# Final residual, squared-norm and output scaling in the expert stage: last token block worked in two column halves, vector order rearranged

A Trainium2 kernel in raw Bass, reviewed for correctness before it was run.

## The reference

~~~python
import jax, jax.numpy as jnp
from jax import lax
import numpy as np
D_MODEL = 1024
BATCH = 1
SEQ = 512
DEPTH = 1
CHUNK = 64
Q_BLOCK = 128
EPS = 1e-6
D_MIX = D_MODEL
SB_WIDTH = D_MIX // 2
SB_HEADS = 8
SB_HEAD_DIM = SB_WIDTH // SB_HEADS
GLA_WIDTH = D_MIX - SB_WIDTH
GLA_HEADS = 4
GLA_DV = GLA_WIDTH // GLA_HEADS
GLA_DK = GLA_DV // 2
GLA_KEY_WIDTH = GLA_HEADS * GLA_DK
GLA_GATE_RANK = 16
GLA_GATE_TAU = 16.0
IN_SIZES = (SB_WIDTH, SB_WIDTH, SB_WIDTH,
            GLA_KEY_WIDTH, GLA_KEY_WIDTH, GLA_WIDTH,
            GLA_GATE_RANK,
            GLA_WIDTH)
D_IN_PROJ = SB_WIDTH * 3 + GLA_KEY_WIDTH * 2 + GLA_WIDTH + GLA_GATE_RANK + GLA_WIDTH
PEER_HEADS = 8
PEER_N_KEYS = 128
PEER_N_EXPERTS = PEER_N_KEYS * PEER_N_KEYS
PEER_QUERY_DIM = 256
PEER_HALF = PEER_QUERY_DIM // 2
PEER_TOPK = 16
PEER_TOKEN_BLOCK = 128
kernel_name = "hybrid_sb_gla_peer_adaln_block"
def _rms(x):
    x32 = x.astype(jnp.float32)
    return (x32 * lax.rsqrt(jnp.mean(x32 * x32, axis=-1, keepdims=True) + EPS)).astype(x.dtype)
def _split_cols(t, sizes):
    outs, start = [], 0
    for s in sizes:
        outs.append(t[..., start:start + s])
        start += s
    return outs
def _heads(t, n_heads):
    b, s, _ = t.shape
    return t.reshape(b, s, n_heads, -1).transpose(0, 2, 1, 3)
def _merge_heads(t):
    b, n, s, d = t.shape
    return t.transpose(0, 2, 1, 3).reshape(b, s, n * d)
def stick_breaking_attention(q, k, v):
    b, h, s, dh = q.shape
    scale = dh ** -0.5
    n_blocks = s // Q_BLOCK
    key_pos = jnp.arange(s)
    def block(i):
        start = i * Q_BLOCK
        qb = lax.dynamic_slice_in_dim(q, start, Q_BLOCK, axis=2)
        z = jnp.einsum('bhtd,bhsd->bhts', qb, k).astype(jnp.float32) * scale
        q_pos = start + jnp.arange(Q_BLOCK)
        causal = key_pos[None, :] < q_pos[:, None]
        log_beta = jax.nn.log_sigmoid(z)
        log_keep = jnp.where(causal, jax.nn.log_sigmoid(-z), 0.0)
        suffix = lax.cumsum(log_keep, axis=3, reverse=True) - log_keep
        w = jnp.where(causal, jnp.exp(log_beta + suffix), 0.0)
        return jnp.einsum('bhts,bhsd->bhtd', w.astype(v.dtype), v)
    out = lax.map(block, jnp.arange(n_blocks))
    return out.transpose(1, 2, 0, 3, 4).reshape(b, h, s, dh)
def gla_chunked(q, k, v, log_a):
    b, h, s, dk = q.shape
    dv = v.shape[-1]
    n_chunks = s // CHUNK
    def to_chunks(t):
        return t.reshape(b, h, n_chunks, CHUNK, t.shape[-1]).transpose(2, 0, 1, 3, 4)
    qc, kc, vc, gc = (to_chunks(t) for t in (q * (dk ** -0.5), k, v, log_a))
    tri = jnp.tril(jnp.ones((CHUNK, CHUNK), dtype=bool))
    def step(state, inp):
        qi, ki, vi, gi = inp
        bcum = jnp.cumsum(gi.astype(jnp.float32), axis=2)
        b_last = bcum[:, :, -1:, :]
        diff = bcum[:, :, :, None, :] - bcum[:, :, None, :, :]
        decay = jnp.exp(jnp.where(tri[:, :, None], diff, -jnp.inf))
        scores = jnp.einsum('bhtd,bhsd,bhtsd->bhts', qi.astype(jnp.float32), ki.astype(jnp.float32), decay)
        o_intra = jnp.einsum('bhts,bhsv->bhtv', scores, vi.astype(jnp.float32))
        o_inter = jnp.einsum('bhtd,bhdv->bhtv', qi.astype(jnp.float32) * jnp.exp(bcum), state)
        k_dec = ki.astype(jnp.float32) * jnp.exp(b_last - bcum)
        new_state = state * jnp.exp(b_last[:, :, 0, :])[..., None] + jnp.einsum('bhsd,bhsv->bhdv', k_dec, vi.astype(jnp.float32))
        return new_state, o_intra + o_inter
    s0 = jnp.zeros((b, h, dk, dv), jnp.float32)
    _, out = lax.scan(step, s0, (qc, kc, vc, gc))
    return out.transpose(1, 2, 0, 3, 4).reshape(b, h, s, dv).astype(v.dtype)
def _head_rms(t, gain, n_heads):
    b, s, w = t.shape
    return _rms(t.reshape(b, s, n_heads, w // n_heads)).reshape(b, s, w) * gain
def peer_layer(h, w_q, keys_a, keys_b, expert_u, expert_v):
    t_tot, d = h.shape
    q = (h @ w_q).reshape(t_tot, PEER_HEADS, PEER_QUERY_DIM)
    q1, q2 = q[..., :PEER_HALF], q[..., PEER_HALF:]
    s1 = jnp.einsum('thd,hkd->thk', q1, keys_a)
    s2 = jnp.einsum('thd,hkd->thk', q2, keys_b)
    v1, i1 = lax.top_k(s1, PEER_TOPK)
    v2, i2 = lax.top_k(s2, PEER_TOPK)
    cand_s = (v1[..., :, None] + v2[..., None, :]).reshape(t_tot, PEER_HEADS, PEER_TOPK * PEER_TOPK)
    cand_i = (i1[..., :, None] * PEER_N_KEYS + i2[..., None, :]).reshape(t_tot, PEER_HEADS, PEER_TOPK * PEER_TOPK)
    top_s, pos = lax.top_k(cand_s, PEER_TOPK)
    idx = jnp.take_along_axis(cand_i, pos, axis=-1)
    gates = jax.nn.softmax(top_s.astype(jnp.float32), axis=-1).astype(h.dtype)
    n_blocks = t_tot // PEER_TOKEN_BLOCK
    def block(args):
        hb, ib, gb = args
        u = expert_u[ib]
        act = jax.nn.gelu(jnp.einsum('td,thkd->thk', hb, u), approximate=False)
        vv = expert_v[ib]
        return jnp.einsum('thk,thkd->td', gb * act, vv)
    out = lax.map(block, (h.reshape(n_blocks, PEER_TOKEN_BLOCK, d),
                          idx.reshape(n_blocks, PEER_TOKEN_BLOCK, PEER_HEADS, PEER_TOPK),
                          gates.reshape(n_blocks, PEER_TOKEN_BLOCK, PEER_HEADS, PEER_TOPK)))
    return out.reshape(t_tot, d)
def setup_inputs(seed: int = 0) -> dict:
    key = jax.random.key(seed)
    ks = jax.random.split(key, 16)
    d = D_MODEL
    nrm = jax.random.normal
    return {
        "x": nrm(ks[0], (BATCH, SEQ, d), jnp.float32),
        "c": nrm(ks[1], (BATCH, d), jnp.float32),
        "w_ada": nrm(ks[2], (DEPTH, d, 6 * d), jnp.float32) * (0.5 * d ** -0.5),
        "b_ada": nrm(ks[3], (DEPTH, 6 * d), jnp.float32) * 0.05,
        "w_in": nrm(ks[4], (DEPTH, d, D_IN_PROJ), jnp.float32) * d ** -0.5,
        "w_gla_gate_up": nrm(ks[5], (DEPTH, GLA_GATE_RANK, GLA_KEY_WIDTH), jnp.float32) * GLA_GATE_RANK ** -0.5,
        "b_gla_gate": nrm(ks[6], (DEPTH, GLA_KEY_WIDTH), jnp.float32) * 0.1,
        "g_sb_norm": 1.0 + 0.02 * nrm(ks[7], (DEPTH, SB_WIDTH), jnp.float32),
        "g_gla_norm": 1.0 + 0.02 * nrm(ks[8], (DEPTH, GLA_WIDTH), jnp.float32),
        "w_out": nrm(ks[9], (DEPTH, D_MIX, d), jnp.float32) * D_MIX ** -0.5,
        "w_peer_q": nrm(ks[10], (DEPTH, d, PEER_HEADS * PEER_QUERY_DIM), jnp.float32) * d ** -0.5,
        "peer_keys_a": nrm(ks[11], (DEPTH, PEER_HEADS, PEER_N_KEYS, PEER_HALF), jnp.float32) * PEER_HALF ** -0.5,
        "peer_keys_b": nrm(ks[12], (DEPTH, PEER_HEADS, PEER_N_KEYS, PEER_HALF), jnp.float32) * PEER_HALF ** -0.5,
        "peer_u": nrm(ks[13], (DEPTH, PEER_N_EXPERTS, d), jnp.float32) * d ** -0.5,
        "peer_v": nrm(ks[14], (DEPTH, PEER_N_EXPERTS, d), jnp.float32) * PEER_HEADS ** -0.5,
        "g_final": 1.0 + 0.02 * nrm(ks[15], (d,), jnp.float32),
    }
def reference(x, c, w_ada, b_ada, w_in, w_gla_gate_up, b_gla_gate, g_sb_norm, g_gla_norm,
              w_out, w_peer_q, peer_keys_a, peer_keys_b, peer_u, peer_v, g_final):
    b, s, d = x.shape
    c_act = jax.nn.silu(c)
    for l in range(DEPTH):
        mod = (c_act @ w_ada[l] + b_ada[l])[:, None, :]
        shift1, scale1, gate1, shift2, scale2, gate2 = _split_cols(mod, (d,) * 6)
        h = _rms(x) * (1.0 + scale1) + shift1
        proj = h @ w_in[l]
        sb_q, sb_k, sb_v, g_q, g_k, g_v, g_lr, g_r = _split_cols(proj, IN_SIZES)
        sb_out = stick_breaking_attention(_heads(sb_q, SB_HEADS), _heads(sb_k, SB_HEADS), _heads(sb_v, SB_HEADS))
        sb_out = _head_rms(_merge_heads(sb_out), g_sb_norm[l], SB_HEADS)
        log_a = jax.nn.log_sigmoid((g_lr @ w_gla_gate_up[l] + b_gla_gate[l]).astype(jnp.float32)) / GLA_GATE_TAU
        gla_out = gla_chunked(_heads(g_q, GLA_HEADS), _heads(g_k, GLA_HEADS), _heads(g_v, GLA_HEADS),
                              _heads(log_a, GLA_HEADS))
        gla_out = _head_rms(_merge_heads(gla_out), g_gla_norm[l], GLA_HEADS) * jax.nn.silu(g_r)
        mixed = jnp.concatenate([sb_out, gla_out], axis=-1) @ w_out[l]
        x = x + gate1 * mixed
        h2 = _rms(x) * (1.0 + scale2) + shift2
        y = peer_layer(h2.reshape(b * s, d), w_peer_q[l], peer_keys_a[l], peer_keys_b[l], peer_u[l], peer_v[l])
        x = x + gate2 * y.reshape(b, s, d)
    return _rms(x) * g_final
_drawn_inputs = setup_inputs
def setup_inputs(seed=0):
    import zlib
    import numpy as np
    out = dict(_drawn_inputs(seed))
    spreads = {}
    factors = {'b_gla_gate': 6.65,
     'g_sb_norm': 125.22,
     'g_gla_norm': 196.848,
     'g_final': 23.561,
     'w_peer_q': 8.0,
     'peer_keys_a': 8.0,
     'peer_keys_b': 8.0,
     'peer_u': 8.0,
     'peer_v': 8.0}
    for name, (base, spread) in spreads.items():
        noise = np.random.default_rng([zlib.crc32(name.encode()), seed]).standard_normal(out[name].shape)
        drawn = base * np.exp(spread * noise) if base else spread * noise
        out[name] = __import__('jax').numpy.asarray(drawn.astype(out[name].dtype))
    for name, factor in factors.items():
        out[name] = (out[name] * factor).astype(out[name].dtype)
    return out
~~~

## The kernel before

This version passed the check below.

Parts that the change does not touch are left out, as marked.

~~~python
from contextlib import ExitStack
import concourse.bass as bass
from concourse import mybir
from concourse.bass import ds
F32 = mybir.dt.float32
F32R = mybir.dt.float32r
BF16 = mybir.dt.bfloat16
U32 = mybir.dt.uint32
I32 = mybir.dt.int32
ALU = mybir.AluOpType
ACT = mybir.ActivationFunctionType
AX = mybir.AxisListType
P = 128
D, T = 1024, 512
KD = D // P
TB = T // P
EPS = 1e-6
SB_HEADS, SB_DH = 8, 64
GLA_HEADS, GLA_DK, GLA_DV, GLA_CHUNK, GLA_RANK, GLA_TAU = 4, 64, 128, 64, 16, 16.0
GLA_PAIRS = GLA_HEADS // 2
N_CHUNKS = T // GLA_CHUNK
PEER_HEADS, N_KEYS, TOPK = 8, 128, 16
SBQ, SBK, GLQ, GLK, GLR, N_PROJ = 0, 4, 8, 10, 12, 16
FRONT_PROJ = GLR
NEG = -3.0e38
MASKED = -1.0e30
CONSTS = 11
FILLS = 4
PAIR_ROWS = [(a, TOPK // (a + 1)) for a in range(TOPK)]
PAIR_START = [sum(n for _, n in PAIR_ROWS[:a]) for a in range(TOPK)]
N_PAIRS = sum(n for _, n in PAIR_ROWS)
PLACE_BITS = 14
N_EXPERTS = N_KEYS * N_KEYS
assert N_EXPERTS == 1 << PLACE_BITS and N_PAIRS << PLACE_BITS < 1 << 24
NEAR = TOPK // 2
NEAR_PAIRS = sum(NEAR // (a + 1) for a in range(NEAR))
PAIR_PARTS = [*((a, 1, 0, NEAR // (a + 1)) for a in range(4)), (4, 4, 0, 1),
              *((a, 1, NEAR // (a + 1), TOPK // (a + 1) - NEAR // (a + 1)) for a in range(5)), (5, 3, 1, 1), (8, 8, 0, 1)]
PICKS = PEER_HEADS * TOPK
G_TOK = 32
G_CELLS = N_EXPERTS * G_TOK
ROW_TOK = P
DENSE = T - ROW_TOK
DENSE_TILES = DENSE // P
G_TILES = DENSE // G_TOK
LOOSE_TILES = 2
LOOSE = LOOSE_TILES * P
SPREADS = LOOSE_TILES * TOPK
TURN_START = [0, 6, 16, 26, 36, 46, 56, 66, 80]
GATED, HOT_END = 121, 110
ROW_PACE = [(10, 0), (24, 9), (56, 20), (80, 26), (128, 57), (248, PICKS)]
SPREAD_AT, SPREAD_PACE, SPREAD_REST = 13, 13.2, 1
# ... lines 53 to 57 left out
ROW_BLOCK = [next(b for b in range(2 * N_KEYS) if rows_by(b + 1) > q) for q in range(PICKS)]
# ... lines 59 to 68 left out
class Projections:
    PAIR = 2
    def __init__(self, nc, ctx, io):
        sb = lambda n, d: ctx.enter_context(nc.sbuf_tensor(n, [P, KD, P], d))
        sem = lambda n: ctx.enter_context(nc.semaphore(n))
# ... lines 74 to 106 left out
def front_stage(nc, io, keep, t16, v8, gx, proj):
    with ExitStack() as ctx:
        sb = lambda n, s, d=F32: ctx.enter_context(nc.sbuf_tensor(n, s, d))
        pb = lambda n, s: ctx.enter_context(nc.psum_tensor(n, s, F32))
        spent = keep["spent"]
        def sem(n):
            spent.append(ctx.enter_context(nc.semaphore(n)))
            return spent[-1]
        xT, mod, h_hi, h_lo = keep["xT"], keep["mod"], keep["h_hi"], keep["h_lo"]
        TURNS, PAIR = FRONT_PROJ // 2, proj.PAIR
        N_ADA, HALF = 3 * KD, KD // 2
        PER_TURN = [3, 2, 3, 2, 3]
        first_of = [KD + sum(PER_TURN[:j]) for j in range(TURNS)]
        BY_TURN = [range(first_of[j], first_of[j + 1]) for j in range(TURNS - 1)]
        BY_VALUE = dict(zip((KD, KD + 2, KD + 4), range(first_of[TURNS - 1], N_ADA)))
# ... lines 122 to 125 left out
        AR, VR, XQ = 4, 4, 4
# ... lines 127 to 159 left out
        N_VAL = 2 * KD
# ... lines 161 to 437 left out
class LinearOperands:
    SCALAR_STEPS, VECTOR_STEPS = 8, 8 + 4 * GLA_PAIRS
    def __init__(self, nc, ctx, t16, gx):
        sb = lambda n, s: ctx.enter_context(nc.sbuf_tensor(n, s, F32, side="right"))
        sem = lambda n: ctx.enter_context(nc.semaphore(n))
# ... lines 443 to 478 left out
    def vector_step(self, dve, n):
        view = lambda tile, p: tile[:, p].rearrange("p (c t) -> p c t", c=N_CHUNKS)
        C = GLA_CHUNK
# ... lines 482 to 513 left out
def stick_breaking(nc, io, keep, t16, v8, catT, operands, proj, blank, g_dram):
    with ExitStack() as ctx:
        sb = lambda n, s, d=F32: ctx.enter_context(nc.sbuf_tensor(n, s, d))
        pb = lambda n, s: ctx.enter_context(nc.psum_tensor(n, s, F32))
        sem = lambda n: ctx.enter_context(nc.semaphore(n))
        ND, IN_FLIGHT, LAG = SB_HEADS // 2 * TB, TB, 2
        BESIDE, PARTS = N_PROJ - FRONT_PROJ, 4
# ... lines 521 to 535 left out
        SCALAR_AT = [1, 2, 3, 8, 8, 9, 9, 10]
        VECTOR_AT = [4, 4, 5, 5, 6, 6, 7, 7, 11, 11, 12, 12, 13, 13, 14, 14]
# ... lines 538 to 551 left out
        def _(pe):
# ... lines 553 to 577 left out
            def outputs(p):
# ... lines 579 to 581 left out
                for s in range(TB):
                    for e in range(2):
                        h = 2 * p + e
                        last = pe.matmul(ps_o[64 * e:64 * e + 64, s * P:T], v8[:, 0, s, h * 64:h * 64 + 64],
                                         w[s][:, p % copies(s), e], start=(s == 0), stop=(s == TB - 1))
                last.then_inc(o_done, 1)
            def beside(d):
                c, part = FRONT_PROJ + d // PARTS, d % PARTS
# ... lines 590 to 607 left out
        def _(act):
            def weights(d):
                p, s = place(d)
                act.wait_ge(suffix_done, d + 1)
                if p >= copies(s):
                    act.wait_ge(o_done, p - copies(s) + 1)
                act.activation(w[s][:, p % copies(s)], scores_of(s), ACT.Exp).then_inc(w_done, 1)
            act.preload_act_table_set("natural_log_exp_and_others")
            for d in range(ND + LAG):
                if d < ND:
# ... lines 618 to 623 left out
                    act.wait_ge(mag_done, d + 1)
                    act.activation(x, x, ACT.Exp, scale=-1.0).then_inc(ez_done, 1)
                    act.wait_ge(ez_done, d + 1)
                    act.activation(x, x, ACT.Ln, bias=1.0).then_inc(lz_done, 1)
                if d >= LAG:
                    weights(d - LAG)
# ... lines 630 to 639 left out
        def _(dve):
            def keep_outputs(p):
                dve.wait_ge(o_done, p + 1)
                dve.tensor_copy(catT[:, p], ps_o[:]).then_inc(o_kept, 1)
            for d in range(ND):
# ... lines 645 to 647 left out
                dve.wait_ge(lz_done, d + 1)
                dve.scalar_tensor_tensor(x, scores_of(s), 0.0, x, ALU.max, ALU.add).then_inc(soft_done, 1)
                dve.wait_ge(soft_done, d + 1)
                if p >= copies(s):
# ... lines 652 to 667 left out
def gated_linear(nc, io, keep, t16, v8, catT, operands):
    with ExitStack() as ctx:
        sb = lambda n, s, d=F32: ctx.enter_context(nc.sbuf_tensor(n, s, d))
        pb = lambda n, s: ctx.enter_context(nc.psum_tensor(n, s, F32))
        sem = lambda n: ctx.enter_context(nc.semaphore(n))
        C, NC = GLA_CHUNK, N_CHUNKS
# ... lines 674 to 702 left out
        def _(act):
            for c in range(TB):
                act.activation(sq[:, c], catT[:, c], ACT.Square).then_inc(sq_done, 1)
            for c in range(TB):
                act.wait_ge(sum_done, c + 1)
                act.activation(rstd[:, c], ps_u[c % 2][:], ACT.Ln, bias=keep["eps"][:], scale=1.0 / SB_DH).then_inc(ln_done, 1)
            for c in range(TB):
                act.wait_ge(ln_done, c + 1)
                act.activation(rstd[:, c], rstd[:, c], ACT.Exp, scale=-0.5).then_inc(rstd_done, 1)
            act.activation(t16[:, GLR:GLR + 4], t16[:, GLR:GLR + 4], ACT.Silu)
            act.preload_act_table_set("natural_log_exp_and_others")
        @block.vector
        def _(dve):
# ... lines 716 to 719 left out
            for h in range(GLA_HEADS):
                dve.wait_ge(s_done, h // 2 * 2 + 2)
                src = ps_o[h][:].rearrange("p (b t) -> p b t", b=TB)
                m = causal[:].rearrange("p (o t) -> p o t", o=1).broadcast_to([P, TB, P])
                dve.tensor_tensor(sc[:, h], src, m, ALU.mult).then_inc(sc_done, 1)
            for c in range(NC - 1):
                dve.wait_ge(u_done, GLA_HEADS * (c + 1))
# ... lines 727 to 730 left out
                for p in range(GLA_PAIRS):
# ... lines 732 to 734 left out
                    else:
                        dve.scalar_tensor_tensor(new, old, carry[:, p, c:c + 1], u, ALU.mult, ALU.add).then_inc(st_done, 1)
                if 1 <= c <= TB:
                    n = c - 1
                    dve.wait_ge(rstd_done, n + 1)
                    dve.scalar_tensor_tensor(catT[:, n], catT[:, n], keep["gains"][:, n:n + 1], rstd[:, n], ALU.mult, ALU.mult)
            for h in range(GLA_HEADS):
                dve.wait_ge(o_done, h // 2 * 2 + 2)
                dve.tensor_copy(t16[:, SBQ + h], ps_o[h][:])
        @block.tensor
        def _(pe):
            def head_sums(c):
                pe.wait_ge(sq_done, c + 1)
                if c >= 2:
                    pe.wait_ge(ln_done, c - 1)
                pe.matmul(ps_u[c % 2][:], keep["pair_ones"][:], sq[:, c], start=True, stop=True).then_inc(sum_done, 1)
            for p in range(GLA_PAIRS):
# ... lines 752 to 766 left out
            chunk_scores(1)
            pe.wait_ge(ln_done, TB)
            pe.wait_ge(kt_done, GLA_PAIRS)
            def update(c):
# ... lines 771 to 779 left out
            for c in range(NC):
# ... lines 781 to 788 left out
                if c >= 1:
                    pe.wait_ge(st_done, GLA_PAIRS * c)
                    for h in range(GLA_HEADS):
# ... lines 792 to 794 left out
                        if c == NC - 1:
                            last.then_inc(o_done, 1)
                        elif h >= GLA_HEADS - 2:
                            last.then_inc(inter, 1)
def mixer_back(nc, io, keep, t16, v8, gx, catT, query, up):
    with ExitStack() as ctx:
        sb = lambda n, s, d=F32: ctx.enter_context(nc.sbuf_tensor(n, s, d))
        pb = lambda n, s: ctx.enter_context(nc.psum_tensor(n, s, F32))
        sem = lambda n: ctx.enter_context(nc.semaphore(n))
        xT, mod, gains = keep["xT"], keep["mod"], keep["gains"]
        h_hi, h_lo = keep["h_hi"], keep["h_lo"]
        WS = 3
        NG = KD - TB
        FIRST_QUERY_AT = (KD - 3, KD - 2)
# ... lines 809 to 840 left out
        def _(act):
# ... lines 842 to 850 left out
            for c in range(2, NG):
                act.activation(sq[:, c], one(TB + c), ACT.Square).then_inc(sq_rest, 1)
            for c in range(NG):
                act.wait_ge(sum_done, c + 1)
                act.activation(rstd[:, c], ps_s[c][:], ACT.Ln, bias=keep["eps"][:], scale=1.0 / GLA_DV).then_inc(ln_done, 1)
                act.wait_ge(ln_done, c + 1)
                act.activation(rstd[:, c], rstd[:, c], ACT.Exp, scale=-0.5).then_inc(rstd_done, 1)
                if c == 0:
                    act.copy(cat_hi[:, 2:4], catT[:, 2:4]).then_inc(chi, 2)
# ... lines 860 to 863 left out
            for n in range(KD):
                if n + 2 < KD:
                    w_high(n + 2)
                act.wait_ge(x_done, n + 1)
                if n >= 2:
                    act.wait_ge(added, n - 1)
                else:
                    act.wait_ge(sum_done, NG)
                act.activation(sq[:, n % 2], xT[:, n], ACT.Square).then_inc(sq2_done, 1)
                if n in FIRST_QUERY_AT:
                    s = FIRST_QUERY_AT.index(n)
# ... lines 875 to 877 left out
            act.wait_ge(sum2_done, 1)
            act.activation(rstd[:, 0], ps_x[:], ACT.Ln, bias=keep["eps"][:], scale=1.0 / D).then_inc(ln2_done, 1)
            act.wait_ge(ln2_done, 1)
            act.activation(rstd[:, 0], rstd[:, 0], ACT.Exp, scale=-0.5).then_inc(rstd2_done, 1)
            for k in range(KD):
                shift = mod[:, 3 * KD + k:3 * KD + k + 1]
                act.wait_ge(sc_done, k + 1)
                act.activation(h_hi[:, k], scaled[:, k % 2], ACT.Identity, bias=shift).then_inc(hi_done, 1)
                if k >= 2:
                    act.wait_ge(lo_done, k - 1)
                act.activation(full[:, k % 2], scaled[:, k % 2], ACT.Identity, bias=shift).then_inc(f_done, 1)
        @block.tensor
        def _(pe):
            keep_warm(pe, keep["ones"], ps_p[2], 4)
            for c in range(NG):
                if c < 2:
                    pe.wait_ge(sq_done, c + 1)
                else:
                    pe.wait_ge(sq_rest, c - 1)
                pe.matmul(ps_s[c][:], keep["ones"][:], sq[:, c], start=True, stop=True).then_inc(sum_done, 1)
            spans = [(0, 0, TB), (1, 0, TB), (0, TB, KD), (1, TB, KD), *((n, 0, KD) for n in range(2, KD))]
            for n, k0, k1 in spans:
                pe.wait_ge(wlo, n + 1)
                if n >= 3:
                    pe.wait_ge(x_done, n - 2)
                for k in range(k0, k1):
                    if n == 0:
# ... lines 905 to 914 left out
            pe.matmul(ps_x[:], keep["ones"][:], sq[:, (KD - 1) % 2], start=False, stop=True).then_inc(sum2_done, 1)
            pe.wait_ge(x_done, KD - 2)
            keep_warm(pe, keep["ones"], ps_p[2], 18)
            pe.wait_ge(query["lo"], 2)
# ... lines 919 to 928 left out
        def _(dve):
# ... lines 930 to 937 left out
            for c in range(2):
                dve.tensor_tensor(sq[:, c], one(TB + c), one(TB + c), ALU.mult).then_inc(sq_done, 1)
            w_low(0)
            cat_low(0, 2)
            cat_low(2, 4)
            for c in range(NG):
                dve.wait_ge(rstd_done, c + 1)
                at = TB + c
                dve.scalar_tensor_tensor(one(at), one(at), gains[:, at:at + 1], rstd[:, c], ALU.mult, ALU.mult).then_inc(normed, 1)
                dve.wait_ge(normed, c + 1)
                dve.tensor_tensor(one(at), one(at), t16[:, GLR + c], ALU.mult).then_inc(cat_done, 1)
                if c == 0:
                    w_low(1)
# ... lines 951 to 954 left out
            for n in range(KD):
                dve.wait_ge(mix_done, n + 1)
                dve.scalar_tensor_tensor(xT[:, n], ps_p[n % 3][:], mod[:, 2 * KD + n:2 * KD + n + 1], xT[:, n],
                                         ALU.mult, ALU.add).then_inc(x_done, 1)
                if n + WS < KD:
                    w_low(n + WS)
# ... lines 961 to 963 left out
                if n == 0:
                    dve.tensor_copy(total, sq[:, 0]).then_inc(added, 1)
                else:
                    dve.wait_ge(added, n)
                    dve.tensor_tensor(total, total, sq[:, n % 2], ALU.add).then_inc(added, 1)
                if n in FIRST_QUERY_AT:
                    s = FIRST_QUERY_AT.index(n)
                    dve.wait_ge(query["hi"], s + 1)
                    dve.tensor_tensor(wq_lo[s], wq[s], wq_hi[s].bitcast(F32), ALU.subtract).then_inc(query["lo"], 1)
            dve.wait_ge(rstd2_done, 1)
            dve.wait_ge(x_done, KD)
            for k in range(KD):
                if k >= 2:
                    dve.wait_ge(f_done, k - 1)
                dve.scalar_tensor_tensor(scaled[:, k % 2], xT[:, k], mod[:, 4 * KD + k:4 * KD + k + 1], rstd[:, 0],
                                         ALU.mult, ALU.mult).then_inc(sc_done, 1)
                if k >= 1:
                    dve.wait_ge(f_done, k)
# ... lines 982 to 984 left out
class UpProducts:
    RING, LEAD, AHEAD, DEEP, FIRST = 4, 2, 3, 6, 2
    def __init__(self, nc, ctx, io, keep):
        sem = lambda n: ctx.enter_context(nc.semaphore(n))
        self.io, self.keep = io, keep
        span = range(self.RING)
        self.raw = [ctx.enter_context(nc.sbuf_tensor(f"u_raw{n}", [P, KD, P], F32)) for n in range(self.FIRST)]
        self.u_in, self.stored = [sem(f"u_in{n}") for n in span], [sem(f"act_stored{n}") for n in span]
        self.hi_done, self.lo_done, self.mul, self.act_done = sem("u_hi_done"), sem("u_lo_done"), sem("u_mul"), sem("u_act_done")
    def buffers(self, nc, ctx, acts):
        sb = lambda n, s, d=F32: ctx.enter_context(nc.sbuf_tensor(n, s, d))
# ... lines 996 to 999 left out
        split = lambda n: self.splits.enter_context(nc.sbuf_tensor(n, [P, KD, P], F32R, side="right"))
        self.hi, self.lo = [split(f"u_hi{n}") for n in span], [split(f"u_lo{n}") for n in span]
        self.act = [sb(f"u_act{n}", [P, DENSE]) for n in span]
        self.ps = [ctx.enter_context(nc.psum_tensor(f"ps_u{n}", [P, T], F32)) for n in range(2)]
# ... lines 1004 to 1033 left out
    def gelu(self, act, b):
        n = b % self.RING
        act.wait_ge(self.mul, b + 1)
        if b >= self.RING:
            act.wait_ge(self.stored[n], 16 * (b // self.RING))
        act.activation(self.act[n][:], self.ps[b % 2][:, 0:DENSE], ACT.Gelu).then_inc(self.act_done, 1)
    def store(self, sp, b):
        sp.wait_ge(self.act_done, b + 1)
        sp.dma_start(self.acts[b], self.act[b % self.RING][:]).then_inc(self.stored[b % self.RING], 16)
    def vector_at(self, dve, b):
        if b + self.LEAD < N_KEYS:
# ... lines 1045 to 1056 left out
class PickedRows:
    RING = 4
    def __init__(self, nc, ctx, io):
        sb = lambda n, s, d=F32: ctx.enter_context(nc.sbuf_tensor(n, s, d))
        sem = lambda n: ctx.enter_context(nc.semaphore(n))
# ... lines 1062 to 1076 left out
    def dot(self, dve, q, h_row):
        n = q % self.RING
        dve.wait_ge(self.row_in[n], 16 * (q // self.RING + 1))
        u = self.row[n][:, 0]
        dve.tensor_tensor_reduce(u, u, h_row[:], 1.0, 0.0, ALU.mult, ALU.add, self.dots[:, q:q + 1]).then_inc(self.dotted, 1)
    def weigh(self, act, q):
        act.wait_ge(self.dotted, q + 1)
        act.activation(self.act[:, q:q + 1], self.dots[:, q:q + 1], ACT.Gelu).then_inc(self.acted, 1)
        act.wait_ge(self.acted, q + 1)
        act.wait_ge(self.gated, q // TOPK + 1)
        act.activation(self.weight[:, q:q + 1], self.act[:, q:q + 1], ACT.Identity, scale=self.gate[:, q:q + 1]).then_inc(self.weighed, 1)
    def add(self, dve, q):
        v, col = self.row[q % self.RING][:, 1], self.weight[:, q:q + 1]
        dve.wait_ge(self.weighed, q + 1)
        if q == 0:
            dve.tensor_scalar(self.y[:], v, col, None, ALU.mult).then_inc(self.added, 1)
        else:
            dve.wait_ge(self.added, q)
            dve.scalar_tensor_tensor(self.y[:], v, col, self.y[:], ALU.mult, ALU.add).then_inc(self.added, 1)
    def vector_at(self, dve, b, h_row):
        for q in range(rows_by(b), rows_by(b + 1)):
# ... lines 1098 to 1103 left out
class Picks:
    def __init__(self, nc, ctx, life, rows):
        sb = lambda n, s, d=F32: ctx.enter_context(nc.sbuf_tensor(n, s, d))
        sem = lambda n: life.enter_context(nc.semaphore(n))
# ... lines 1108 to 1117 left out
    def gates_of(self, dve, g):
        ex, tot = self.ex, self.tot
        dve.wait_ge(self.e_done, g + 1)
        dve.tensor_reduce(tot[:], ex[:], AX.X, ALU.add).then_inc(self.chain, 1)
        dve.wait_ge(self.chain, g * 3 + 1)
        dve.reciprocal(tot[:], tot[:]).then_inc(self.chain, 1)
        dve.wait_ge(self.chain, g * 3 + 2)
        dve.tensor_tensor(self.gate[:, :, self.own(g)], ex[:], tot[:].broadcast_to([P, TB, TOPK]), ALU.mult).then_inc(self.chain, 1)
        dve.wait_ge(self.chain, g * 3 + 3)
        dve.tensor_copy(self.rows.gate[:, self.own(g)], self.gate[:, 0, self.own(g)]).then_inc(self.rows.gated, 1)
# ... lines 1128 to 1150 left out
def retrieval(nc, life, io, keep, picks, up, rows, h_row, query, g_dram, spread):
    with ExitStack() as ctx:
        sb = lambda n, s, d=F32: ctx.enter_context(nc.sbuf_tensor(n, s, d))
        pb = lambda n, s: ctx.enter_context(nc.psum_tensor(n, s, F32))
        sem = lambda n: life.enter_context(nc.semaphore(n))
# ... lines 1156 to 1190 left out
        LAST = PEER_HEADS - 1
        Q_AT, S_AT = 1, 3
        IOTAS = TOPK + 1 + P // G_TOK * (1 + LOOSE_TILES) + 1
# ... lines 1194 to 1215 left out
        def gpsimd(pool):
# ... lines 1217 to 1228 left out
            pool.wait_ge(iota_done, IOTAS - 1)
            pool.tensor_tensor(picks.token[:], picks.token[:], picks.offset[:], ALU.add).then_inc(iota_done, 1)
            q = 0
            for g in range(PEER_HEADS):
# ... lines 1233 to 1285 left out
        def scalar(act):
            def soft(h):
                act.wait_ge(e_in, h + 1)
                act.activation(ex[:], ex[:], ACT.Exp).then_inc(e_done, 1)
            def query_high(h):
                for s in range(2):
# ... lines 1292 to 1453 left out
def dense_gates(nc, life, keep, picks, up, rows, h_row, g_dram, g_stored):
    with ExitStack() as ctx:
        sb = lambda n, s, d=F32: ctx.enter_context(nc.sbuf_tensor(n, s, d))
        pb = lambda n, s: ctx.enter_context(nc.psum_tensor(n, s, F32))
        sem = lambda n: life.enter_context(nc.semaphore(n))
        TILE = DENSE_TILES - 1
# ... lines 1460 to 1462 left out
        BATCH, PB, PER = 8, 4, 4
        ON_ACT = 2
        ON_DVE = BATCH - ON_ACT
        HB = 2
# ... lines 1467 to 1479 left out
        FPB = BATCH // PER
        N_BATCH = P // BATCH
        PER_TILE = G_TOK // BATCH
        FIRST = TURN_START[PEER_HEADS]
        OPENING = 3
        LAST = PEER_HEADS - 1
# ... lines 1486 to 1491 left out
        def vector(dve):
            done = [0]
            def link(ins):
                done[0] += 1
                ins.then_inc(chain, 1)
# ... lines 1497 to 1515 left out
            for n in range(2):
                dve.tensor_scalar(minus[:, n], cols[:, 2 * n], -1.0, None, ALU.mult).then_inc(minus_done, 1)
            for x in range(N_BATCH):
                n, t0 = x % HB, x * BATCH
# ... lines 1520 to 1524 left out
                for o in range(ON_DVE):
                    dve.tensor_scalar(hot_i[n][:, o], keep["iota"][:], cols[:, 0, t0 + o:t0 + o + 1], cols[:, 2, t0 + o:t0 + o + 1],
                                      ALU.is_equal, ALU.mult).then_inc(hot, 1)
                for i, b in enumerate(blocks_at(x)):
                    up.vector_at(dve, b)
# ... lines 1530 to 1567 left out
        def scalar(act):
            def hot_rows(x):
                if x >= HB:
                    act.wait_ge(g_done, (x - HB + 1) * FPB)
                for o in range(ON_ACT):
                    t = x * BATCH + ON_DVE + o
                    if x > 0:
                        act.wait_ge(hot_act, (x - 1) * ON_ACT + o + 1)
                    act.activation(apart[o][:], keep["iota"][:], ACT.Abs, bias=minus[:, 0, t:t + 1]).then_inc(apart_done, 1)
                for o in range(ON_ACT):
                    t = x * BATCH + ON_DVE + o
                    act.wait_ge(apart_done, x * ON_ACT + o + 1)
                    act.activation(hot_i[x % HB][:, ON_DVE + o], apart[o][:], ACT.Relu, bias=cols[:, 2, t:t + 1],
                                   scale=minus[:, 1, t:t + 1]).then_inc(hot_act, 1)
            for b in range(FIRST, FIRST + OPENING):
                up.scalar_before(act, b)
# ... lines 1584 to 1619 left out
def experts(nc, life, io, keep, up, rows, h_row, g_dram, g_stored, spread):
    with ExitStack() as ctx:
        sb = lambda n, s, d=F32: ctx.enter_context(nc.sbuf_tensor(n, s, d))
        pb = lambda n, s: ctx.enter_context(nc.psum_tensor(n, s, F32))
        sem = lambda n: life.enter_context(nc.semaphore(n))
        xT, mod, ident = keep["xT"], keep["mod"], keep["ident"]
        VS, AS, WS = 3, 4, 3
        HC, QUAD = D // 2, 4
        v_raw = [sb(f"v_raw{n}", [P, D]) for n in range(VS)]
        v_hi = [sb(f"v_hi{n}", [P, D], F32R) for n in range(VS)]
        v_lo = [sb(f"v_lo{n}", [P, D], F32R) for n in range(VS)]
        wt = [*(sb(f"act{n}", [P, DENSE]) for n in range(AS - 2)), *up.act[0:2]]
        w_hi = [sb(f"w_hi{n}", [P, DENSE], F32R) for n in range(WS)]
        w_lo = [sb(f"w_lo{n}", [P, DENSE], F32R) for n in range(WS)]
        gates = [sb(f"gates{n}", [P, G_TILES, QUAD, G_TOK]) for n in range(2)]
        flat = lambda t: t[:].rearrange("p k e -> p (k e)")
        x_nat = [flat(t) for t in up.raw]
        up.splits.close()
        over = lambda n: ctx.enter_context(nc.sbuf_tensor(n, [P, D], F32, side="right"))[:]
        gate2, g_fin = over("gate2_rows"), over("g_final_rows")
        y_row, squared, y_pair = rows.y[:], rows.row[0][:, 1], [rows.row[n][:, 1] for n in (1, 2)]
        total, rstd = sb("square_sums", [P, TB]), sb("rstd_rows", [P, TB])
        ps_y = [[pb(f"ps_y{b}{c}", [P, HC]) for c in range(2)] for b in range(DENSE_TILES)]
        ps_a = up.ps
        v_in = [sem(f"v_in{n}") for n in range(VS)]
        a_in = [sem(f"a_in{n}") for n in range(AS)]
        g_in = [sem(f"g_in{n}") for n in range(2)]
        fin_in, stored = sem("g_final_in"), sem("stored")
        vhi, vlo, v_mul, w_done, whi, wlo = sem("v_hi_done"), sem("v_lo_done"), sem("v_mul"), sem("w_gated"), sem("w_hi_done"), sem("w_lo_done")
        extra, extra_kept = sem("extra_done"), sem("extra_kept")
        y_done, x_done, chain = sem("y_done"), sem("x2_done"), sem("x2_chain")
        sq_done, ln_done, rstd_done, o_done = sem("sq_y_done"), sem("ln_y_done"), sem("rstd_y_done"), sem("out_done")
        OPENING = N_KEYS - GATED
        EXTRAS = 2 + 2 * TB
        out_row = [r[:, 0] for r in rows.row]
        BY_TILE = N_KEYS - WS
        block_ok = lambda b: 0 <= b < N_KEYS
        def sync(sp):
            def load_v(i):
                if i >= VS:
                    sp.wait_ge(vlo, i - VS + 1)
                sp.dma_start(v_raw[i % VS][:], io["v"][i]).then_inc(v_in[i % VS], 16)
            def load_gates(g):
                if g >= 2:
                    sp.wait_ge(w_done, QUAD * (g - 1))
                src = g_dram.rearrange("(a p i t) o -> p a i (t o)", a=G_TILES, p=P, t=G_TOK)[:, :, g * QUAD:(g + 1) * QUAD]
                sp.dma_start(gates[g % 2][:], src).then_inc(g_in[g % 2], 16)
            def load_act(i):
                sp.wait_ge(up.stored[i % up.RING], 16 * (i // up.RING + 1))
                if i >= AS:
                    sp.wait_ge(wlo, i - AS + 1)
                sp.dma_start(wt[i % AS][:], up.acts[i]).then_inc(a_in[i % AS], 16)
            for i in range(-OPENING, N_KEYS):
                if i < 0:
# ... lines 1674 to 1688 left out
                    if i == -1:
                        sp.wait_ge(up.stored[0], 16 * (N_KEYS // up.RING))
                        load_act(2)
                    continue
                if i < 2:
                    up.store(sp, N_KEYS - 2 + i)
                if i == 0:
                    sp.wait_ge(up.stored[1], 16 * (N_KEYS // up.RING))
                    load_act(3)
                if i == 2:
                    sp.wait_ge(up.mul, N_KEYS)
                    sp.dma_start(g_fin, io["g_final"].broadcast_to([P, D])).then_inc(fin_in, 16)
                if block_ok(i + 3):
                    load_v(i + 3)
                if block_ok(i + 4):
                    load_act(i + 4)
                if i % QUAD == 2 and i + 6 < N_KEYS:
                    load_gates((i + 6) // QUAD)
            for b in range(TB):
                sp.wait_ge(o_done, b + 1)
                sp.dma_start(io["out"][b], out_row[b]).then_inc(stored, 16)
            sp.wait_ge(stored, 16 * TB)
        def gpsimd(pool):
            pass
        def scalar(act):
            def split_v(i):
                act.wait_ge(v_in[i % VS], 16 * (i // VS + 1))
                if i >= VS:
                    act.wait_ge(v_mul, i - VS + 1)
                    act.wait_ge(vlo, i - VS + 1)
                act.copy(v_hi[i % VS][:], v_raw[i % VS][:]).then_inc(vhi, 1)
            def w_high(i):
                act.wait_ge(w_done, i + 1)
                if i >= WS:
                    act.wait_ge(v_mul, i - WS + 1)
                act.copy(w_hi[i % WS][:], wt[i % AS][:]).then_inc(whi, 1)
            def keep_extra(n):
# ... lines 1726 to 1728 left out
                act.copy(to, ps_a[n % 2][:]).then_inc(extra_kept, 1)
            def squares(b):
                act.wait_ge(x_done, b + 1)
                act.activation(squared, x_nat[b], ACT.Square, accum_out=total[:, b:b + 1]).then_inc(sq_done, 1)
                act.wait_ge(sq_done, b + 1)
                act.activation(total[:, b:b + 1], total[:, b:b + 1], ACT.Ln, bias=keep["eps"][:], scale=1.0 / D).then_inc(ln_done, 1)
                act.wait_ge(ln_done, b + 1)
                act.activation(rstd[:, b:b + 1], total[:, b:b + 1], ACT.Exp, scale=-0.5).then_inc(rstd_done, 1)
            for i in range(-OPENING, N_KEYS):
                if i <= 0:
                    up.scalar_before(act, N_KEYS + i)
                if i < 0:
                    up.scalar_after(act, N_KEYS + i)
                if block_ok(i + 2):
                    split_v(i + 2)
                    w_high(i + 2)
                if 0 <= i < EXTRAS:
                    keep_extra(i)
                if i < 0:
                    rows.scalar_at(act, N_KEYS + i)
                if i > 0:
                    rows.scalar_at(act, N_KEYS + i - 1)
                if N_KEYS + i == ROW_BLOCK[PICKS - 1] + 2:
                    act.preload_act_table_set("natural_log_exp_and_others")
            squares(0)
            for b in range(1, TB):
                squares(b)
        def vector(dve):
            def w_low(i):
                dve.wait_ge(whi, i + 1)
                if i >= WS:
                    dve.wait_ge(v_mul, i - WS + 1)
                dve.tensor_tensor(w_lo[i % WS][:], wt[i % AS][:], w_hi[i % WS][:].bitcast(F32), ALU.subtract).then_inc(wlo, 1)
            def weigh(i):
                g = i // QUAD
                dve.wait_ge(a_in[i % AS], 16 * (i // AS + 1))
                dve.wait_ge(g_in[g % 2], 16 * (g // 2 + 1))
                w = wt[i % AS][:].rearrange("p (a t) -> p a t", a=G_TILES)
                dve.tensor_tensor(w, w, gates[g % 2][:, :, i % QUAD], ALU.mult).then_inc(w_done, 1)
            def split_v(i):
                dve.wait_ge(vhi, i + 1)
                if i >= VS:
                    dve.wait_ge(v_mul, i - VS + 1)
                dve.tensor_tensor(v_lo[i % VS][:], v_raw[i % VS][:], v_hi[i % VS][:].bitcast(F32), ALU.subtract).then_inc(vlo, 1)
            steps = [0]
            def link(ins):
                steps[0] += 1
                ins.then_inc(chain, 1)
                dve.wait_ge(chain, steps[0])
            def residual(b):
                x = x_nat[b]
                y = y_pair[b % 2]
                dve.wait_ge(y_done, b)
                for c in range(2):
                    half = slice(c * HC, c * HC + HC)
                    if b == TB - 1:
                        dve.wait_ge(y_done, b + c)
                    link(dve.tensor_tensor(y[:, half], ps_y[b - 1][c][:], gate2[:, half], ALU.mult))
                    if b == TB - 1:
                        link(dve.tensor_tensor(x[:, half], x[:, half], y[:, half], ALU.add))
                if b == TB - 1:
                    dve.sem_inc(x_done, 1)
                else:
                    dve.tensor_tensor(x, x, y, ALU.add).then_inc(x_done, 1)
            def row_residual(step):
                if step == 0:
                    dve.wait_ge(extra_kept, EXTRAS)
                    dve.wait_ge(rows.added, PICKS)
                    link(dve.tensor_tensor(y_row, y_row, gate2, ALU.mult))
                else:
                    dve.tensor_tensor(x_nat[0], x_nat[0], y_row, ALU.add).then_inc(x_done, 1)
            def scale(b):
                dve.wait_ge(rstd_done, b + 1)
                if b == 0:
                    dve.wait_ge(fin_in, 16)
                dve.scalar_tensor_tensor(out_row[b], x_nat[b], rstd[:, b:b + 1], g_fin, ALU.mult, ALU.mult).then_inc(o_done, 1)
            for i in range(-OPENING, N_KEYS):
                if i < 0:
                    up.vector_at(dve, N_KEYS + i)
                if block_ok(i + 1):
                    w_low(i + 1)
                if block_ok(i + 2):
                    weigh(i + 2)
                rows.vector_at(dve, N_KEYS + i, h_row)
                if N_KEYS + i == ROW_BLOCK[PICKS - 1] + 2:
                    rows.add(dve, PICKS - 1)
                if block_ok(i + 2):
                    split_v(i + 2)
                if N_KEYS - 5 <= i < N_KEYS - 3:
                    row_residual(i - (N_KEYS - 5))
            scale(0)
            for b in range(1, TB + 1):
                if b < TB:
                    residual(b)
                if b >= 2:
                    scale(b - 1)
        def tensor(pe):
            def tile_products(i, b, cols):
                first, end = i == 0, i == N_KEYS - 1
                at = slice(b * P, (b + 1) * P)
                hi, lo = w_hi[i % WS][:, at], w_lo[i % WS][:, at]
                halves = [(ps_y[b][c][:], slice(c * HC, c * HC + HC)) for c in cols]
                for out, c in halves:
                    pe.matmul(out, hi, v_hi[i % VS][:, c], start=first, stop=False)
                for out, c in halves:
                    pe.matmul(out, hi, v_lo[i % VS][:, c], start=False, stop=False)
                for out, c in halves:
                    last = pe.matmul(out, lo, v_hi[i % VS][:, c], start=False, stop=end)
                return last
            def v_products(i):
                pe.wait_ge(vlo, i + 1)
# ... lines 1840 to 1875 left out
def program(nc, io):
    with ExitStack() as top:
        sb = lambda n, s, d=F32: top.enter_context(nc.sbuf_tensor(n, s, d))
# ... lines 1879 to 1883 left out
        g_dram = nc.dram_tensor("gate_tiles", [G_TILES * G_CELLS, 1], F32, kind="Internal").ap()
        keep["filled"] = top.enter_context(nc.semaphore("gates_filled"))
        keep["spent"] = []
        keep["w_out_in"] = top.enter_context(nc.semaphore("w_out_in"))
        with ExitStack() as mix:
            msb = lambda n, s, d=F32: mix.enter_context(nc.sbuf_tensor(n, s, d, side="right"))
# ... lines 1890 to 1892 left out
            with ExitStack() as weights:
                for n, d in (("neg_ones_r", F32R), ("neg_tri_r", F32R), ("ident_b", BF16), ("future", BF16)):
                    keep[n] = weights.enter_context(nc.sbuf_tensor(n, [P, P], d))
# ... lines 1896 to 1900 left out
                blank = linear.enter_context(nc.sbuf_tensor("blank", [P, D], F32, side="right"))
# ... lines 1902 to 1905 left out
            keep["w_out"] = out_weights.enter_context(nc.sbuf_tensor("w_out_raw", [P, KD, KD, P], F32))
# ... lines 1907 to 1909 left out
            query = {
                "ps": [query_banks.enter_context(nc.psum_tensor(f"ps_q{s}", [P, T], F32, side="right")) for s in range(2)],
                **{n: top.enter_context(nc.semaphore(f"query_{n}")) for n in ("hi", "lo", "done")},
                "keys": keys, "keys_in": [top.enter_context(nc.semaphore(f"keys_in{s}")) for s in range(2)],
            }
            mixer_back(nc, io, keep, t16, v8, gx, catT, query, up)
        acts = nc.dram_tensor("activations", [N_KEYS, P, DENSE], F32, kind="Internal").ap()
        spread = top.enter_context(nc.semaphore("gates_spread"))
        g_stored = [top.enter_context(nc.semaphore(f"g_stored{n}")) for n in range(2)]
# ... lines 1919 to 1948 left out
def kernel(**inputs):
# ... lines 1950 to 1954 left out
    io = {n: nc.dram_tensor(f"in_{n}", a.shape, mybir.dt.from_np(a.dtype), kind="ExternalInput").ap() for n, a in arrays.items()}
    io["out"] = nc.dram_tensor("out_0", (TB, P, D), F32, kind="ExternalOutput").ap()
# ... lines 1957 to 1992 left out
~~~

## The change

The change shortens the serial tail after the last expert products. The last token block is processed in two 512-column halves, so ScalarE can square one half while VectorE still adds the other. The two partial sums are joined before the log and exp. Scaling and storing of that block are also done by half, so the first store can start earlier. All residuals are moved ahead of the scalings of blocks 1 to 3, so VectorE does not wait for the norm of block 1 before the last residual.

~~~diff
--- before.py
+++ after.py
@@ -1638,16 +1638,18 @@
         over = lambda n: ctx.enter_context(nc.sbuf_tensor(n, [P, D], F32, side="right"))[:]
         gate2, g_fin = over("gate2_rows"), over("g_final_rows")
         y_row, squared, y_pair = rows.y[:], rows.row[0][:, 1], [rows.row[n][:, 1] for n in (1, 2)]
         total, rstd = sb("square_sums", [P, TB]), sb("rstd_rows", [P, TB])
+        half_sums = sb("half_sums", [P, 2])
         ps_y = [[pb(f"ps_y{b}{c}", [P, HC]) for c in range(2)] for b in range(DENSE_TILES)]
         ps_a = up.ps
         v_in = [sem(f"v_in{n}") for n in range(VS)]
         a_in = [sem(f"a_in{n}") for n in range(AS)]
         g_in = [sem(f"g_in{n}") for n in range(2)]
         fin_in, stored = sem("g_final_in"), sem("stored")
         vhi, vlo, v_mul, w_done, whi, wlo = sem("v_hi_done"), sem("v_lo_done"), sem("v_mul"), sem("w_gated"), sem("w_hi_done"), sem("w_lo_done")
         extra, extra_kept = sem("extra_done"), sem("extra_kept")
+        half_done, joined = sem("x2_half_done"), sem("square_sums_joined")
         y_done, x_done, chain = sem("y_done"), sem("x2_done"), sem("x2_chain")
         sq_done, ln_done, rstd_done, o_done = sem("sq_y_done"), sem("ln_y_done"), sem("rstd_y_done"), sem("out_done")
         OPENING = N_KEYS - GATED
         EXTRAS = 2 + 2 * TB
@@ -1703,12 +1705,16 @@
                 if block_ok(i + 4):
                     load_act(i + 4)
                 if i % QUAD == 2 and i + 6 < N_KEYS:
                     load_gates((i + 6) // QUAD)
-            for b in range(TB):
+            for b in range(TB - 1):
                 sp.wait_ge(o_done, b + 1)
                 sp.dma_start(io["out"][b], out_row[b]).then_inc(stored, 16)
-            sp.wait_ge(stored, 16 * TB)
+            for c in range(2):
+                half = slice(c * HC, c * HC + HC)
+                sp.wait_ge(o_done, TB + c)
+                sp.dma_start(io["out"][TB - 1][:, half], out_row[TB - 1][:, half]).then_inc(stored, 16)
+            sp.wait_ge(stored, 16 * (TB + 1))
         def gpsimd(pool):
             pass
         def scalar(act):
             def split_v(i):
@@ -1749,11 +1755,23 @@
                 if i > 0:
                     rows.scalar_at(act, N_KEYS + i - 1)
                 if N_KEYS + i == ROW_BLOCK[PICKS - 1] + 2:
                     act.preload_act_table_set("natural_log_exp_and_others")
-            squares(0)
-            for b in range(1, TB):
+            def last_squares():
+                b = TB - 1
+                for c in range(2):
+                    half = slice(c * HC, c * HC + HC)
+                    act.wait_ge(half_done, c + 1)
+                    act.activation(squared[:, half], x_nat[b][:, half], ACT.Square, accum_out=half_sums[:, c:c + 1]).then_inc(sq_done, 1)
+                act.wait_ge(sq_done, TB + 1)
+                act.activation(total[:, b:b + 1], half_sums[:, 1:2], ACT.Identity, bias=half_sums[:, 0:1]).then_inc(joined, 1)
+                act.wait_ge(joined, 1)
+                act.activation(total[:, b:b + 1], total[:, b:b + 1], ACT.Ln, bias=keep["eps"][:], scale=1.0 / D).then_inc(ln_done, 1)
+                act.wait_ge(ln_done, b + 1)
+                act.activation(rstd[:, b:b + 1], total[:, b:b + 1], ACT.Exp, scale=-0.5).then_inc(rstd_done, 1)
+            for b in range(TB - 1):
                 squares(b)
+            last_squares()
         def vector(dve):
             def w_low(i):
                 dve.wait_ge(whi, i + 1)
                 if i >= WS:
@@ -1784,12 +1802,10 @@
                     if b == TB - 1:
                         dve.wait_ge(y_done, b + c)
                     link(dve.tensor_tensor(y[:, half], ps_y[b - 1][c][:], gate2[:, half], ALU.mult))
                     if b == TB - 1:
-                        link(dve.tensor_tensor(x[:, half], x[:, half], y[:, half], ALU.add))
-                if b == TB - 1:
-                    dve.sem_inc(x_done, 1)
-                else:
+                        dve.tensor_tensor(x[:, half], x[:, half], y[:, half], ALU.add).then_inc(half_done, 1)
+                if b < TB - 1:
                     dve.tensor_tensor(x, x, y, ALU.add).then_inc(x_done, 1)
             def row_residual(step):
                 if step == 0:
                     dve.wait_ge(extra_kept, EXTRAS)
@@ -1800,9 +1816,12 @@
             def scale(b):
                 dve.wait_ge(rstd_done, b + 1)
                 if b == 0:
                     dve.wait_ge(fin_in, 16)
-                dve.scalar_tensor_tensor(out_row[b], x_nat[b], rstd[:, b:b + 1], g_fin, ALU.mult, ALU.mult).then_inc(o_done, 1)
+                for c in range(2 if b == TB - 1 else 1):
+                    half = slice(c * HC, c * HC + HC) if b == TB - 1 else slice(0, D)
+                    dve.scalar_tensor_tensor(out_row[b][:, half], x_nat[b][:, half], rstd[:, b:b + 1], g_fin[:, half],
+                                             ALU.mult, ALU.mult).then_inc(o_done, 1)
             for i in range(-OPENING, N_KEYS):
                 if i < 0:
                     up.vector_at(dve, N_KEYS + i)
                 if block_ok(i + 1):
@@ -1816,13 +1835,12 @@
                     split_v(i + 2)
                 if N_KEYS - 5 <= i < N_KEYS - 3:
                     row_residual(i - (N_KEYS - 5))
             scale(0)
-            for b in range(1, TB + 1):
-                if b < TB:
-                    residual(b)
-                if b >= 2:
-                    scale(b - 1)
+            for b in range(1, TB):
+                residual(b)
+            for b in range(1, TB):
+                scale(b)
         def tensor(pe):
             def tile_products(i, b, cols):
                 first, end = i == 0, i == N_KEYS - 1
                 at = slice(b * P, (b + 1) * P)
~~~

## The check

The check is the build for the chip, then a run in the instruction-level simulator with its race detector on. The run must end, and the outputs must be finite and agree with the reference within bounds. The ways it can end:

A. it passes
B. a data race: two accesses to the same memory (SBUF, PSUM or DRAM) that nothing orders, a PSUM bank conflict among them
C. a semaphore race: a wait that different increments can meet, or an increment or clear that is not ordered with a wait and can change what the wait sees
D. deadlock or hang: instructions wait on each other for ever, whether the build finds the cycle, the simulator stops, or the run times out
E. NaN or inf turns up in an output or on the way
F. wrong values: finite, but they differ from the reference by more than the check allows
G. a read of memory that was never written or still holds another tile's data, or an access out of bounds
H. the build refuses the kernel: no space, an operand or instruction that the hardware rules do not allow, or a check of the builder such as low-precision accumulation
I. the chip stops the program with an error

## The review, before the run

With TB = 4, HC = 512 and DENSE_TILES = 3, the change touches only the tail of `experts`.

**Semaphore counts.**
- `x_done` now gets 3 increments: `row_residual(1)`, `residual(1)` and `residual(2)`. The largest visible wait is `squares(2)`, for 3. The old fourth wait is replaced by `half_done` 1 and 2, which the two half adds supply.
- `sq_done` gets 3 + 2 = 5, and the wait is `TB + 1` = 5, so both half sums exist before the join.
- `joined` gets 1 and the wait is for 1. `ln_done` and `rstd_done` each reach 4. `scale(3)` waits for `rstd_done` 4.
- `o_done` gets 3 + 2 = 5. SP waits for 1, 2, 3, then `TB + c` = 4 and 5. `stored` gets 5 × 16 = 80, and the wait is `16 * (TB + 1)` = 80.
- `chain` follows `steps[0]`, so dropping links shifts no target.

**Deadlock.** VectorE now runs `scale(0)`, residuals 1, 2, 3, then scales 1, 2, 3. Apart from `chain`, which VectorE raises itself, the residuals wait only on `y_done`, which comes from PE. No visible PE wait depends on a scale or a residual. ScalarE takes x_done 2, x_done 3, half_done 1, half_done 2, all issued before `scale(1)`. No cycle is visible.

**Least trusted place: reuse of `y_pair`.** `y_pair[b % 2]` gives `residual(1)` and `residual(3)` the same buffer, `rows.row[2][:, 1]`.
- `residual(1)` ends with `dve.tensor_tensor(x, x, y, ALU.add)`, which reads it without a direct wait.
- Previously `scale(1)` sat in between, and its `rstd_done` wait implied `x_done` 2. That protection is gone.
- What remains is `residual(2)`. Its two multiplies go through `link`, which waits on VectorE for their completion. They stand after the add of `residual(1)` in a strict FIFO, so their completion implies that the add is finished.
- The code already relies on ordered completion within VectorE. In `mixer_back` two `sq_done` increments are issued back to back and PE waits for `c + 1`.
- The read is therefore finished before the first multiply of `residual(3)` starts.

**Other buffers.**
- `x_nat[3]`: VectorE writes half 1 while ScalarE reads half 0. The columns are disjoint. `scale(3)` reads both after half_done → Square → rstd_done.
- `squared`: ScalarE has passed `sq_done` 3 before `last_squares` overwrites it. The two half writes are disjoint.
- `half_sums`: the columns are written separately by `accum_out` and read only after `sq_done` 5. The old code also used `accum_out` without initialising its destination, so it writes rather than adds.
- `total[:, 3]`: the Identity write, the in-place Ln and the Exp are separated by `joined` and `ln_done`.
- `out_row[b]` is `row[b][:, 0]`, disjoint from `squared` and `y_pair`, which use `[:, 1]`. Its old row users are finished through `rows.added` at PICKS.
- `ps_y[2][0]` and `ps_y[2][1]` are separate banks. The `y_done` waits for 3 and 4 are unchanged.

**Output DMA.** Both half stores write disjoint columns of `io["out"][3]`, each after its own `o_done`. The shared `stored` semaphore is tested only for the full total.

**Build.** `half_sums` adds 8 bytes per partition (before any padding) and is the last SBUF allocation visible in `experts`, so it moves nothing there. There are two more semaphores. Slices of 2-D views match forms already used (`y[:, half]`, `gate2[:, half]`). Identity with a `[P, 1]` bias is already used in `mixer_back`. ScalarE's skill page puts the cheap filler functions in every table set, so no harmful table switch is expected.

**Numerics.** Adding two fp32 partial sums of 512 squares in place of one sum of 1024 changes only rounding. The join has scale 1, and `1.0 / D` is still applied in the Ln.

The remaining doubt is how strictly the race detector treats the `y_pair` reuse, and whether hidden allocation is tight.

Chances: A 0.88, B 0.05, C 0.02, D 0.01, E 0.005, F 0.01, G 0.01, H 0.01, I 0.005.

Forecast: A.

## The result

The version passed the check. It also gave the right result on a Trainium2 chip.

## Which parts matter

Each of these was run through the same check:

- the change without its part at lines 1707 to 1710 (from `for b in range(TB):`) of the kernel before: failed with a data race ("RaceCondition: Single-core race (core 0) / READ(row3) without proper synchronization with prior op WRITE(row3) which is DVE instruction #2189, but this READ is only synchronized with DVE instructions through #2188. The current op is SDMA packets on HWDGE queue of SP (qSPDynamicHW) engines 0,1,2,3,4,5,6,7,8,9,10,11,12,13,14,15 (#657 on engine 0). / Prior Instruction I-18837 : DVE TensorScalarPtr out=[dt.float32@row3_set+512:[[2048, 128], [1, 512]]] in=[dt.float32@u_raw3_set+512:[[1024, 128], [1, 512]], dt.float32@rstd_rows_set+3:[[4, 128], [1, 1]], dt.flo")
- the change without its part at lines 1753 to 1756 (from `squares(0)`) of the kernel before: deadlocked ("DeadlockException: Deadlock detected! / simulate(): machine quiescent with 11 timeline(s) still parked — deadlock: /   core 0 I-15431: parked on DeviceAcquire { device: Engine { engine: Activation, component: WAIT_STAGE }, role: OTHER, parts: DeviceParts { mask: 65535, mode: 0 } }")

## Why

**Store of the last block.** `scale(0)`, `scale(1)` and `scale(2)` bring `o_done` to 3. In `scale(3)`, `for c in range(2 if b == TB - 1 else 1):` issues two instructions, so `o_done` reaches 4 after columns 0 to 511 and 5 after columns 512 to 1023. SP follows with `sp.wait_ge(o_done, TB + c)` and stores only `out_row[TB - 1][:, half]`.

The run with the old store loop decides this. There the trip b = 3 waits for 4 and stores the whole row. The detector reported a read of `row3` against a prior VectorE write at `row3_set+512`, 512 elements wide, with scalar `rstd_rows_set+3`. That is the c = 1 half of `scale(3)`. The read was synchronized "only" through #2188, one instruction short of #2189.

**Norm of the last block.** `x_done` now gets three increments: `row_residual(1)`, `residual(1)` and `residual(2)`. `residual(3)` increments `half_done` twice instead. `last_squares` waits for `half_done` 1 and 2, so the counts meet.

The run with the old ScalarE calls decides this too. In code order, VectorE finishes `residual(3)` without touching `x_done`, and later `scale(3)` waits for `rstd_done` 4. ScalarE, after `squares(2)`, would run `squares(3)`, whose `act.wait_ge(x_done, b + 1)` asks for 4. The total stays at 3, so ScalarE waits on an increment that no code makes, VectorE waits on ScalarE, and SP waits on `o_done`. The run deadlocked with an Activation wait stage parked. The message shows one of 11 parked timelines and does not name the semaphore, so this reading comes from the counts.

**Joining the sums.** Both accumulated columns are complete when `act.wait_ge(sq_done, TB + 1)` passes, since 3 + 2 = 5. `act.wait_ge(joined, 1)` orders the Identity write before the in-place Ln, and `ln_done` 4 orders the Ln before the Exp. Waiting for `TB` would let the join read `half_sums[:, 1:2]` before its increment arrives (not run).

**Reuse of `y_pair[1]`.** `residual(1)` and `residual(3)` share it. The old order placed `scale(1)` between them, and its `rstd_done` wait implied that `residual(1)` had finished. In the new order, `residual(2)`, which stood there before too, is all that is left between them. Both its multiplies go through `link`, which waits on `chain`; they come after the add of `residual(1)` on the same engine. The detector's wording, "synchronized with DVE instructions through #2188", suggests that it counts an engine's instructions as a prefix, so one wait covers all earlier ones. Removing those links was not run, so whether this reuse strictly needs them is not settled; the add of `residual(2)` needs them in any case, since it reads the `y` that the multiplies have just written.

**Dropped link in `residual(3)`.** The old code linked each half add and then did `dve.sem_inc(x_done, 1)`. The new code puts the increment on the add with `.then_inc(half_done, 1)`. The Trainium skill ("PSUM — Partial Sum Buffer") asks for this: the increment belongs on the producing instruction. VectorE next reads `x_nat[3]` in `scale(3)`, after `rstd_done` 4, which follows both `half_done` waits.

**Final wait.** Three whole stores and two half stores give 5 × 16 = 80, and SP waits for `16 * (TB + 1)` = 80. Leaving it at 64 would let SP finish with a store in flight (not run).

The PE tail that raises `y_done` is left out, so its order against the split reads of `ps_y[2]` rests on the passing check. No timing is shown, so whether the change saves time is not settled.

## On a chip

The version also gave the right result on a Trainium2 chip, so for this kernel the chip's answer is known, though how often it was run, and how fast, is not shown. In general a simulator pass need not show how DMA completions interleave; here the five final stores share `stored`, and the Trainium skill ("DMA: Bandwidth & Descriptors") says only the full count means all data has landed, which the wait for 80 respects.

## The review in hindsight

The forecast was right. The deciding step was the semaphore table: it noted that "The old fourth wait is replaced by `half_done` 1 and 2", and that SP waits "for 1, 2, 3, then `TB + c` = 4 and 5". These are the two places where the runs with a part left out failed, one by deadlock and one by a data race.

The review gave its least trust to `y_pair`, and argued it correctly. It found that the wait of `scale(1)` no longer stood between the two uses, then closed the gap with the linked multiplies of `residual(2)` and the order within VectorE. The passing check agrees, though no run isolates that argument.

The review also covers the dropped links: it says that they shift no chain target, and that `scale(3)` reads both halves of `x_nat[3]` after half_done → Square → rstd_done. It does not spell out that the increment moved from a separate `dve.sem_inc` onto the add itself.

## What to carry to other kernels

When one instruction is split into halves that each increment a semaphore, recount every waiter of that semaphore: a consumer left at the old count can read a half still being written, as the detector reported for the store of `row3` in the run with the old loop. When a producer moves its increments to a new semaphore, search for every wait that still needs the old total, since one left behind can deadlock. When several DMAs that are in flight together share a completion semaphore, wait for the full total of all of them.
